# A change to a kernel

A Trainium2 kernel in raw Bass. Each change is traced through the code before it is run; then its result is given, and at the end why.

## The inputs

From the reference program:

~~~python
D_MODEL = 1024
BATCH = 1
SEQ = 512
DEPTH = 1
PLE_DIM = 256
M_HEADS = 4
M_HEAD_DIM = 128
M_WIDTH = M_HEADS * M_HEAD_DIM
M_CONV = 4
M_CHUNK = 64
DA_HEADS = 4
DA_HEAD_DIM = 64
DA_V_DIM = 2 * DA_HEAD_DIM
DA_QK_WIDTH = DA_HEADS * 2 * DA_HEAD_DIM
DA_WIDTH = DA_HEADS * DA_V_DIM
Q_BLOCK = 128
REL_BUCKETS = 32
REL_MAX_DIST = 128
D_FF = 2816
FFN_CONV = 3
N_BRANCHES = 2
EPS = 1e-6
NEG_BIG = -1e30
SPLITS = (M_WIDTH, M_WIDTH, M_WIDTH, M_WIDTH, M_HEADS, M_HEADS,
          DA_QK_WIDTH, DA_QK_WIDTH, DA_WIDTH, N_BRANCHES * D_MODEL)
IN_COLS = sum(SPLITS)
_first_inputs = first_inputs
DEPTH_2 = 2
N_MIXERS = 3
BLOCK = 128
NORM_EPS = 1e-6
SB_HEADS = 16
SB_HEAD_DIM = 64
SB_WIDTH = SB_HEADS * SB_HEAD_DIM
MLA_HEADS = 8
MLA_NOPE_DIM = 128
MLA_ROPE_DIM = 64
MLA_QK_DIM = MLA_NOPE_DIM + MLA_ROPE_DIM
MLA_V_DIM = 128
MLA_Q_RANK = 256
MLA_KV_RANK = 128
MLA_WIDTH = MLA_HEADS * MLA_V_DIM
ROPE_THETA = 10000.0
SWA_HEADS = 16
SWA_KV_HEADS = 4
SWA_HEAD_DIM = 64
H_A = 8
def setup_inputs(seed=0):
    out = dict(first_inputs(seed))
    for name, value in second_inputs(seed + 1).items():
        if name != "x":
            out[name + "_2"] = value
    for name, value in third_inputs(seed + 2).items():
        if name != "x":
            out[name + "_3"] = value
    return out
def setup_inputs(seed=0):
    import zlib
    import numpy as np
    out = dict(_drawn_inputs(seed))
    spreads = {}
    factors = {'m_conv_b': 7.518,
     'norm_ple_g': 8.0,
     'l0_norm_2': 8.0,
     'l1_norm_2': 8.0,
     'l1_q_a_norm_2': 8.0,
     'l1_kv_a_norm_2': 8.0,
     'l1_q_head_norm_2': 8.0,
     'l1_k_head_norm_2': 8.0,
     'norm_post_g_3': 23.424,
     'b_ada_3': 8.0,
     'norm_pre_g_3': 8.0,
     'sgu_ln_g_3': 6.527,
     'sgu_ln_b_3': 6.444,
     'sgu_b_3': 6.519,
     'fox_b_f_3': 3.939,
     'gnorm_a_g_3': 5.737,
     'gnorm_b_g_3': 5.94}
    for name, (base, spread) in spreads.items():
        noise = np.random.default_rng([zlib.crc32(name.encode()), seed]).standard_normal(out[name].shape)
        drawn = base * np.exp(spread * noise) if base else spread * noise
        out[name] = __import__('jax').numpy.asarray(drawn.astype(out[name].dtype))
    for name, factor in factors.items():
        out[name] = (out[name] * factor).astype(out[name].dtype)
    return out
~~~

## The kernel

This version passes the check below. Parts that the changes do not touch are left out, as marked.

~~~python
from contextlib import ExitStack
import numpy as np
import concourse.bass as bass
from concourse import mybir
F32 = mybir.dt.float32
F32R = mybir.dt.float32r
ALU = mybir.AluOpType
ACT = mybir.ActivationFunctionType
AX = mybir.AxisListType
P = 128
S = 512
D = 1024
DT = D // P
NQ = S // P
PANEL = 2048
D_FF = 2816
FT = D_FF // P
CH = FT // 2
M_HEADS, M_W, M_CONV = 4, 512, 4
DA_HEADS, DA_W, DA_D = 4, 512, 64
LAM_INIT = 0.2
REL_BUCKETS, REL_MAX_DIST = 32, 128
SB_HEADS, SB_D = 16, 64
SB_PAIRS = SB_HEADS // 2
MLA_HEADS, MLA_ROPE = 8, 64
MLA_QK = 128 + MLA_ROPE
Q_RANK, KV_RANK = 256, 128
FOX_HEADS, FOX_D = 8, 64
EPS = 1e-6
NEG = -1e30
NREL = P + S
BLK = [S - P * i for i in range(NQ)]
OFF = [0, 512, 896, 1152]
ZOFF = [0, 512, 1024, 896]
STRIPS = sum(BLK)
NADA = 36
PCOLS = dict(
# ... lines 38 to 41 left out
CCOLS = dict(ident=128, ones=128, tri=128, nots=128, neg=128, causal=128, trig=512)
NCONR = 640
def offsets(cols):
    at, out = 0, {}
    for name, n in cols.items():
        out[name] = at
        at += n
    return out, at
POFF, NPAR = offsets(PCOLS)
COFF, NCON = offsets(CCOLS)
G_IF, G_VM, G_OG, G_MQK = 0, 1, 3, 5
G_VD, G_DQK = 9, 11
G_MERGE, G_OUT1, G_FFN1 = 15, 27, 31
G_PLE = G_FFN1 + 3 * CH
G_PGATE = G_PLE + 1
G_SBV = G_PGATE + 4
G_SBG, G_SBQK, G_OUT2 = G_SBV + 4, G_SBV + 8, G_SBV + 16
G_LAT = G_OUT2 + 4
G_MLG, G_MLV, G_MLH, G_OUT3 = G_LAT + 2, G_LAT + 6, G_LAT + 7, G_LAT + 15
G_FFN2 = G_OUT3 + 4
G_U = G_FFN2 + 3 * CH
G_VG, G_FV, G_FF, G_FQK, G_OUT4 = G_U + 2, G_U + 4, G_U + 6, G_U + 7, G_U + 11
G_FFN3 = G_OUT4 + 4
NPANEL = G_FFN3 + 3 * CH
ARENA_N = 17472
def build(nc, x_in, p_in, par_in, con_in, hot_in, rows_in, sguw_in, w_in, ada_in, rel_tmp, out, stage):
    with ExitStack() as ctx:
        def sb(name, shape, dt=F32):
            return ctx.enter_context(nc.sbuf_tensor(name, shape, dt))
        sems = {}
        def sem(name):
            if name not in sems:
                sems[name] = ctx.enter_context(nc.semaphore(name))
            return sems[name]
        X = sb("X", [P, DT, S])
        HH = sb("HH", [P, DT, S], F32R)
        HL = sb("HL", [P, DT, S], F32R)
        YH = sb("YH", [P, DT, S], F32R)
        YL = sb("YL", [P, DT, S], F32R)
        WT = [sb(f"WT{i}", [P, PANEL]) for i in range(2)]
        WH = [sb(f"WH{i}", [P, PANEL], F32R) for i in range(2)]
        WL = [sb(f"WL{i}", [P, PANEL], F32R) for i in range(2)]
        PAR = sb("PAR", [P, NPAR])
        CON = sb("CON", [P, NCON])
        CONR = sb("CONR", [P, NCONR], F32R)
        LBH = sb("LBH", [P, STRIPS], F32R)
        LBL = sb("LBL", [P, STRIPS], F32R)
        MOD = sb("MOD", [P, 72])
        COLS = sb("COLS", [P, 64])
        ARENA = sb("ARENA", [P, ARENA_N])
        PS = ctx.enter_context(nc.psum_tensor("PS", [P, 8, S], F32))
        PSF = PS[:, :, :].rearrange("p b n -> p (b n)")
        def par(name, i=0, rows=slice(0, P)):
            return PAR[rows, bass.ds(POFF[name] + i, 1)]
        def con(name):
            return CON[:, COFF[name]:COFF[name] + CCOLS[name]]
        IDENT, ONES, CAUSAL, NEGM = (con(n) for n in ("ident", "ones", "causal", "neg"))
        IDENT_R, ONES_R, TRI_R, NOTS_R, NEGM_R = (CONR[:, COFF[n]:COFF[n] + P] for n in ("ident", "ones", "tri", "nots", "neg"))
        def pick(h, k):
            return CON[0:k, COFF["ident"] + h:COFF["ident"] + h + 1].to_broadcast([k, P])
        class Carve:
            def __init__(self, at=0):
                self.at = at
            def __call__(self, n):
                piece = ARENA[:, self.at:self.at + n]
                self.at += n
                assert self.at <= ARENA_N, self.at
                return piece
            def tiles(self, k, n=S):
                return self(k * n).rearrange("p (k n) -> p k n", k=k)
        a = Carve(ARENA_N - 9 * S)
        NT, NRS = a.tiles(8), a(S)
        a = Carve()
        VM, OG, QB, KB = a.tiles(NQ, M_W), a.tiles(4), a.tiles(2), a.tiles(2)
        AMB, ARG, CQ, HB = a(STRIPS), a(STRIPS), a.tiles(2), a.tiles(2)
        SQB, EGB, RSB, TB = a(S), a(S), a(S), a(S)
        LROW = [a(S) for _ in range(6)]
        a = Carve()
        VD, BT, QB_, KB_ = a.tiles(NQ, DA_W), a.tiles(4), a.tiles(2), a.tiles(2)
        SS, AJ, AT, HB_ = a.tiles(4), a.tiles(2), a.tiles(2), a.tiles(2)
        SQB_, RSB_, TB_, HOT = a(S), a(S), a(S), a(2 * NREL)
        a = Carve()
        GS, MIX, MT = a.tiles(4), a.tiles(8), a.tiles(2)
        a = Carve()
        CV, GE, GT = a.tiles(4), a.tiles(2), a.tiles(2)
        ada_at = a.at
        ADA = [a(2048) for _ in range(3)]
        PIN = a.tiles(2)
        ACC = ARENA[:, ada_at:ada_at + DT * S].rearrange("p (k n) -> p k n", k=DT)
        a = Carve()
        PPR, PSG = a.tiles(8), a.tiles(2)
        a = Carve()
        SV, SG, SQ_, SK_ = a.tiles(NQ, D), a.tiles(8), a.tiles(2), a.tiles(2)
        AZ, LB, ST = [a(STRIPS) for _ in range(2)], [a(STRIPS) for _ in range(2)], a(S)
        a = Carve()
        LV, LG, SQR = a.tiles(NQ, D), a.tiles(8), a.tiles(4)
        RAW = QKT0 = a.tiles(4)
        QKT = [QKT0, a.tiles(4)]
        RK, KBASE = a(S), a(S)
        PB, PT = a.tiles(2), a.tiles(2)
        RQ = PB[:, 0, :]
        a = Carve()
        GSQ = ARENA[:, 0:8 * S].rearrange("p (k n) -> p k n", k=8)
        UG, VGT, FV = a.tiles(4), a.tiles(NQ, 512), a.tiles(NQ, 512)
        LNB, SGW, SGB = a.tiles(2), a(1024).rearrange("p (h i) -> p h i", h=8), a(512).rearrange("p (q i) -> p q i", q=4)
        YA, YB = a.tiles(4), a.tiles(4)
        FQ, FK = a.tiles(2), a.tiles(2)
        PB_, PT_ = a.tiles(2), a.tiles(2)
        NCUM = a(S)
        STAT = a(64)
        n_panels = [G_MERGE, G_PLE, G_SBV, G_LAT, G_FFN2, NPANEL][stage]
        block = ctx.enter_context(nc.Block())
        def psb(b, rows=slice(0, P)):
            return PS[rows, b, :]
# ... lines 156 to 161 left out
            def panel(g, s):
                sp.wait_ge(sem("w_lo"), g - 1)
                sp.dma_start(WT[s][:, :], w_in[bass.ds(g, 1)].rearrange("a p n -> (a p) n")).then_inc(sem(f"w_dma{s}"), 16)
# ... lines 165 to 177 left out
            def store():
                sp.wait_ge(sem("x_final"), 1)
                sp.dma_start(out, X[:, :, :]).then_inc(sem("out_dma"), 16)
                sp.wait_ge(sem("out_dma"), 16)
            def ada(aidx, s, first=False):
                if not first:
                    sp.wait_ge(sem("ada_used"), aidx - 2)
                sp.dma_start(ADA[s], ada_in[bass.ds(aidx, 1)].rearrange("a p n -> (a p) n")).then_inc(sem(f"ada_dma{s}"), 16)
# ... lines 186 to 207 left out
        def _(pool):
            def low(g, s):
                pool.wait_ge(sem("w_hi"), g + 1)
                nc.gpsimd.tensor_tensor(WL[s][:, :], WT[s][:, :], WH[s][:, :].bitcast(F32),
                                        ALU.subtract).then_inc(sem("w_lo"), 1)
            last = n_panels
            with pool.Fori(0, last // 2) as i:
                low(2 * i, 0)
                low(2 * i + 1, 1)
            if last % 2:
                low(last - 1, 0)
        @block.tensor
        def _(pe):
            n = dict(phase=0, sq=0, h=0, pending=False)
            tiles = [0]
            def end_phase():
                n["phase"] += 1
                pe.drain().then_inc(sem("phase_end"), 1)
                pe.wait_ge(sem("phase_end"), 3 * n["phase"])
            def open_panel(g):
                pe.wait_ge(sem("w_lo"), g + 1)
                return g
            def take():
                t = tiles[0]
                tiles[0] += 1
                b = t % 2
                if t >= 2:
                    pe.wait_ge(sem(f"a_free{b}"), t // 2)
                return b
            def exact3(o, w, r, first, last):
                i0 = nc.tensor.matmul(o, w[0], r[0], start=first, stop=False, skip_group_check=True)
                nc.tensor.matmul(o, w[0], r[1], start=False, stop=False, skip_group_check=True)
                i2 = nc.tensor.matmul(o, w[1], r[0], start=False, stop=last, skip_group_check=True)
                return i0, i2
            def wtile(s, kt, ncol, k, c0, c1, base=0):
                w = lambda t: t[s][:, base + k * ncol + c0:base + k * ncol + c1]
                return w(WH), w(WL)
            def used(g, i0):
                if not (isinstance(g, int) and g == 0):
                    i0.then_inc(sem("w_used"), 1)
            def feature_tiles(g, s, kt, ncol, rh, rl, cols, base=0, first_of_panel=True, bank=None, done="a_done"):
                for j, c in enumerate(cols):
                    b = take() if bank is None else bank(j)
                    for k in range(kt):
                        if kt == DT:
                            h_tile(k)
                        i0, i2 = exact3(psb(b), wtile(s, kt, ncol, k, c, c + P, base), (rh(k), rl(k)), k == 0, k == kt - 1)
                        if first_of_panel and j == 0 and k == 0:
                            used(g, i0)
                    i2.then_inc(sem(done), 1)
# ... lines 258 to 273 left out
            def square(k):
                pe.wait_ge(sem("sq_ready"), n["sq"] + k + 1)
                i = nc.tensor.matmul(psb(3), ONES, NT[:, k, :], start=k == 0, stop=k == DT - 1, skip_group_check=True)
                if k == DT - 1:
                    i.then_inc(sem("ms_ready"), 1)
                    n["sq"] += DT
            def norm(first=0, ready=True):
                for k in range(first, DT):
                    square(k)
                if ready:
                    n["pending"] = True
            def h_tile(k):
                if n["pending"]:
                    pe.wait_ge(sem("h_ready"), n["h"] + k + 1)
                    if k == DT - 1:
                        n["pending"] = False
                        n["h"] += DT
            def panel_h(g):
                open_panel(g)
                feature_tiles(g, g % 2, 8, 256, h_hi, h_lo, (0, P))
            def v_panel(g):
                open_panel(g)
                token_tiles(g, g % 2, 8, 256, 256, (HH, HL))
            def out_gemm(g0, ready=True):
                for g in range(g0, g0 + 4):
                    open_panel(g)
                    feature_tiles(g, g % 2, 8, 256, y_hi, y_lo, (0, P))
                    if g > g0:
                        square(2 * (g - g0) - 2)
                        square(2 * (g - g0) - 1)
                norm(first=6, ready=ready)
# ... lines 305 to 440 left out
                def down(c, s, last=False):
                    g = g0 + 3 * c + 4 - (2 if last else 0)
                    open_panel(g)
                    pe.wait_ge(sem("g_ready"), down0 + c + 1)
                    for j in range(8):
                        b = 4 + j % 4
                        pe.wait_ge(sem("b_read"), b0 + 8 * c + j + 1)
                        for k in range(2):
                            i0, i2 = exact3(psb(b), wtile(s, 2, D, k, P * j, P * j + P), (YH[:, k, :], YL[:, k, :]), k == 0, k == 1)
                            if j == 0 and k == 0:
                                used(g, i0)
                        i2.then_inc(sem("b_done"), 1)
                def ada(aidx0, step=0):
                    for q in range(3):
                        s = q
                        pe.wait_ge(sem(f"ada_dma{s}"), 16 * (aidx0 // 3 + 1) if isinstance(aidx0, int) else 16 * step + 16)
                        for col in range(2):
                            for k in range(8):
                                m = nc.tensor.matmul(PS[:, 2, bass.ds(2 * (aidx0 + q) + col, 1)], ADA[s][:, 256 * k + P * col:256 * k + P * col + P],
                                                     COLS[:, 8 + k:9 + k], start=k == 0, stop=k == 7, skip_group_check=True)
                        m.then_inc(sem("ada_used"), 1)
# ... lines 462 to 500 left out
            for p in range(SB_PAIRS):
# ... lines 502 to 504 left out
                for i in (0, 1, 3, 2):
                    for e in range(2):
                        b0, r = 2 + 3 * e, slice(64 * e, 64 * e + 64)
                        z = PSF[:, S * b0 + ZOFF[i]:S * b0 + ZOFF[i] + BLK[i]]
                        nc.tensor.matmul(z, SK_[r, p % 2, P * i:P * (i + 1)], SQ_[r, p % 2, P * i:S], start=i != 3, stop=False,
                                         skip_group_check=True)
                for e in range(2):
                    for i in range(NQ):
                        o = S * (2 + 3 * e) + ZOFF[i]
                        m = nc.tensor.matmul(PSF[:, o:o + P], IDENT_R, NOTS_R, start=False, stop=False, skip_group_check=True)
                    m.then_inc(sem("z_ready"), 1)
                if p < SB_PAIRS - 1:
                    panel_h(G_SBQK + p + 1)
                for e in range(2):
# ... lines 519 to 521 left out
                    for i in range(NQ):
                        for j in range(i, NQ):
                            o = S * b0 + ZOFF[i] + P * (j - i)
                            for part in (LBH, LBL):
                                m = nc.tensor.matmul(PSF[:, o:o + BLK[j]], TRI_R if j == i else ONES_R, part[:, ZOFF[j]:ZOFF[j] + BLK[j]],
                                                     start=False, stop=j == NQ - 1 and part is LBL, skip_group_check=True)
                    m.then_inc(sem("sf_ready"), 1)
                pe.wait_ge(sem("sa_ready"), 2 * p + 2)
                for i in range(NQ):
                    for e in range(2):
                        w = 2 * p + e
                        m = nc.tensor.matmul(PS[64 * e:64 * e + 64, 2 + 3 * e, P * i:S], SV[:, i, 64 * w:64 * w + 64],
                                             AZ[e][:, ZOFF[i]:ZOFF[i] + BLK[i]], start=i == 0, stop=i == NQ - 1, skip_group_check=True)
                        if i == NQ - 1:
                            m.then_inc(sem("so_ready"), 1)
# ... lines 537 to 609 left out
            for h in range(MLA_HEADS):
                pe.wait_ge(sem("mlqk_ready"), h + 1)
                QK = QKT[h % 2]
                def score(j, o):
                    q, k = slice(P * j, P * (j + 1)), slice(0, P * (j + 1))
                    nc.tensor.matmul(o, QK[:, 0, q], QK[:, 2, k], start=True, stop=False, skip_group_check=True)
                    nc.tensor.matmul(o, QK[:, 1, q], QK[:, 3, k], start=False, stop=False, skip_group_check=True)
                    return nc.tensor.matmul(o[:, P * j:P * (j + 1)], IDENT, NEGM, start=False, stop=True, skip_group_check=True)
                def out_free():
                    if h >= 2:
                        pe.wait_ge(sem("mlo_read"), h - 1)
# ... lines 621 to 654 left out
                    def score(j, o):
                        r = slice(64 * e, 64 * e + 64)
                        nc.tensor.matmul(o, FQ[r, p % 2, P * j:P * (j + 1)], FK[r, p % 2, 0:P * (j + 1)], start=True, stop=False,
                                         skip_group_check=True)
                        nc.tensor.matmul(o, pick(w, 8), NCUM[0:8, 0:P * (j + 1)], start=False, stop=False, skip_group_check=True)
                        return nc.tensor.matmul(o[:, P * j:P * (j + 1)], IDENT, NEGM, start=False, stop=True, skip_group_check=True)
                    def out_free():
                        if p >= 2:
                            pe.wait_ge(sem("fo_read"), p - 1)
# ... lines 664 to 679 left out
        def _(act):
            n = dict(phase=0, nt=0, ms=0, att=0, x=0)
            tiles = [0]
            def end_phase():
                n["phase"] += 1
                act.drain().then_inc(sem("phase_end"), 1)
                act.wait_ge(sem("phase_end"), 3 * n["phase"])
            def f(o, i, fn, **kw):
                return nc.scalar.activation(o, i, fn, **kw)
            def high(g, s):
                act.wait_ge(sem(f"w_dma{s}"), 16 * (g // 2 + 1))
                if g >= 2:
                    act.wait_ge(sem("w_used"), g - 1)
                nc.scalar.copy(WH[s][:, :], WT[s][:, :]).then_inc(sem("w_hi"), 1)
            def next_panel(g):
                if g + 1 < n_panels:
                    high(g + 1, (g + 1) % 2)
            def take():
                t = tiles[0]
                tiles[0] += 1
                act.wait_ge(sem("a_done"), t + 1)
                return t % 2
            def skip(k):
                tiles[0] += k
            def free(i, b):
                i.then_inc(sem(f"a_free{b}"), 1)
            def squares(src, k0=0, k1=DT):
                for k in range(k0, k1):
                    if n["ms"]:
                        act.wait_ge(sem("x_new"), n["x"] + k + 1)
                    else:
                        act.wait_ge(sem(f"x_dma{k // 2}"), 16)
                    f(NT[:, k, :], src[:, k, :], ACT.Square).then_inc(sem("sq_ready"), 1)
# ... lines 713 to 728 left out
            def out_gemm(g0, src=X, **kw):
                for q in range(4):
                    next_panel(g0 + q)
                    skip(2)
                    if q:
                        squares(src, 2 * q - 2, 2 * q)
                norm(src, first=6, **kw)
            def v_panel(g, dst, c0):
                next_panel(g)
                for q in range(2):
                    b = take()
                    free(nc.scalar.copy(dst[:, 2 * q:2 * q + 2, c0:c0 + 256], PS[:, b, :].rearrange("p (t n) -> p t n", t=2)), b)
            def gate_panel(g, dst, fn):
                next_panel(g)
                for q in range(2):
                    b = take()
                    free(f(dst[q], psb(b), fn), b)
# ... lines 746 to 764 left out
            def silus(h):
                for q, dst in ((0, QB), (1, KB)):
                    act.wait_ge(sem("mcv_ready"), 2 * h + q + 1)
                    f(dst[:, h % 2, :], CQ[:, q, :], ACT.Silu).then_inc(sem("mqk_ready"), 1)
            def m_root():
                act.wait_ge(sem("mms"), n.setdefault("mms", 0) + 1)
                n["mms"] += 1
                f(RSB, psb(7), ACT.Sqrt, scale=1.0 / P, bias=par("eps")).then_inc(sem("mrs_ready"), 1)
# ... lines 773 to 799 left out
            def qk_copy(g, Q, K, w, name, scale=1.0):
                next_panel(g)
                for dst, sc in ((Q, scale), (K, 1.0)):
                    b = take()
                    f(dst[:, w % 2, :], psb(b), ACT.Copy, scale=sc).then_inc(sem(f"a_free{b}"), 1)
                act.drain().then_inc(sem(name), 2)
            def d_root():
                act.wait_ge(sem("dms"), n.setdefault("dms", 0) + 1)
                n["dms"] += 1
                c = (1.0 - LAM_INIT) ** 2
                f(RSB_, psb(7), ACT.Sqrt, scale=1.0 / (P * c), bias=par("eps_da")).then_inc(sem("drs_ready"), 1)
            def at_copy(v, j):
                act.wait_ge(sem("tr_ready"), v + 1)
                nc.scalar.copy(AT[:, j % 2, 0:P * (j + 1)], PS[:, 4 + j % 2, 0:P * (j + 1)]).then_inc(sem("at_ready"), 1)
# ... lines 814 to 850 left out
                def mid(c):
                    for q in range(2):
                        if conv:
                            act.wait_ge(sem("cv_ready"), v0 + 2 * c + q + 1)
                            f(GE[:, q, :], CV[:, 2 + q, :], ACT.Gelu_apprx_tanh).then_inc(sem("ge_ready"), 1)
                        else:
                            act.wait_ge(sem("a_done"), t0 + 4 * c + q + 1)
                            b = (t0 + q) % 2
                            free(f(GE[:, q, :], psb(b), ACT.Silu), b)
                def hi(k, gk):
                    s = gk % 2
                    act.wait_ge(sem(f"w_dma{s}"), w_base(k, gk))
                    act.wait_ge(sem("w_used"), k - 1)
                    nc.scalar.copy(WH[s][:, :], WT[s][:, :]).then_inc(sem("w_hi"), 1)
                def w_base(k, gk):
                    return 16 * (gk // 2 + 1) + (k - gk) * 8
                high(g0 + 1, (g0 + 1) % 2)
                if not conv:
                    mid(0)
                    high(g0 + 2, g0 % 2)
                else:
                    high(g0 + 2, g0 % 2)
                    mid(0)
                with act.Fori(0, (CH - 1) // 2) as i:
                    for h in range(2):
                        c = 2 * i + h
                        g = g0 + 2 + 3 * h
                        hi(g + 1 + 6 * i, g + 1)
                        if not conv:
                            mid(c + 1)
                            hi(g + 2 + 6 * i, g + 2)
                        else:
                            hi(g + 2 + 6 * i, g + 2)
                            mid(c + 1)
                        hi(g + 3 + 6 * i, g + 3)
                next_panel(g0 + 3 * CH - 1)
                tiles[0] = t0 + 4 * CH
                n["ge"] = e0 + 2 * CH
                if conv:
                    n["cv"] = v0 + 2 * CH
            f(COLS[:, 8:16], PAR[:, POFF["c"]:POFF["c"] + 8], ACT.Silu).then_inc(sem("c_ready"), 1)
            ffn(G_FFN1, True)
            if stage == 1:
                return
            next_panel(G_PLE)
            for j in range(8):
                b = take()
                free(nc.scalar.copy(PPR[:, j, :], psb(b)), b)
            norm()
            for q in range(4):
                next_panel(G_PGATE + q)
                for e in range(2):
                    k = 2 * q + e
                    b = take()
                    if k >= 2:
                        act.wait_ge(sem("pg_used"), k - 1)
                    f(PSG[:, e, :], psb(b), ACT.Sigmoid).then_inc(sem(f"a_free{b}"), 1)
                    act.drain().then_inc(sem("pg_ready"), 1)
                if q:
                    squares(X, 2 * q - 2, 2 * q)
            norm(first=6, split=False)
            if stage == 2:
                return
            norm()
            for q in range(4):
                v_panel(G_SBV + q, SV, 256 * q)
            for q in range(4):
                gate_panel(G_SBG + q, [SG[:, 2 * q, :], SG[:, 2 * q + 1, :]], ACT.Silu)
            qk_copy(G_SBQK, SQ_, SK_, 0, "sqk_ready", scale=SB_D ** -0.5)
            for p in range(SB_PAIRS):
                for e in range(2):
                    act.wait_ge(sem("saz_ready"), 2 * p + e + 1)
                    f(AZ[e], AZ[e], ACT.Exp, scale=-1.0)
                    act.drain()
                    f(AZ[e], AZ[e], ACT.Ln, bias=1.0).then_inc(sem("sln_ready"), 1)
                if p < SB_PAIRS - 1:
                    qk_copy(G_SBQK + p + 1, SQ_, SK_, p + 1, "sqk_ready", scale=SB_D ** -0.5)
                for e in range(2):
                    act.wait_ge(sem("sf_ready"), 2 * p + e + 1)
                    b0 = 2 + 3 * e
                    f(AZ[e], PSF[:, S * b0:S * b0 + STRIPS], ACT.Exp).then_inc(sem("sa_ready"), 1)
            end_phase()
            out_gemm(G_OUT2)
            if stage == 3:
                return
            def attention(w, pb, pt, scale, meanwhile=None):
                for step in range(NQ + 2):
                    if step == 2 and meanwhile:
                        meanwhile()
                    if step < NQ:
                        v = n["att"] + NQ * w + step
                        act.wait_ge(sem("nm_ready"), v + 1)
                        if NQ * w + step >= 2:
                            act.wait_ge(sem("ptr_ready"), v - 1)
                        f(pb[:, step % 2, 0:P * (step + 1)], PS[:, 2 + step % 2, 0:P * (step + 1)], ACT.Exp, scale=scale(step),
                          bias=COLS[:, 16 + step:17 + step], accum_out=COLS[:, step:step + 1]).then_inc(sem("pe_exp"), 1)
                    if step >= 2:
                        j = step - 2
                        act.wait_ge(sem("ptr_ready"), n["att"] + NQ * w + j + 1)
                        nc.scalar.copy(pt[:, j % 2, 0:P * (j + 1)], PS[:, 4 + j % 2, 0:P * (j + 1)]).then_inc(sem("pt_ready"), 1)
            for q in range(2):
                next_panel(G_LAT + q)
                for e in range(2):
                    b = take()
                    k = 2 * q + e
                    f(SQR[:, k, :], psb(b), ACT.Square)
                    free(nc.scalar.copy(RAW[:, k, :] if k < 3 else KBASE, psb(b)), b)
            act.drain().then_inc(sem("lsq_ready"), 1)
            for q in range(4):
                gate_panel(G_MLG + q, [LG[:, 2 * q, :], LG[:, 2 * q + 1, :]], ACT.Silu)
            b = take()
            free(f(RQ, psb(b), ACT.Sqrt, scale=1.0 / Q_RANK, bias=par("eps")), b)
            b = take()
            free(f(RK, psb(b), ACT.Sqrt, scale=1.0 / KV_RANK, bias=par("eps")), b)
            act.drain().then_inc(sem("lroot_ready"), 1)
            next_panel(G_MLV)
            for t in range(NQ):
                for c in range(2):
                    b = take()
                    free(nc.scalar.copy(LV[:, t, S * c:S * (c + 1)], psb(b)), b)
            def mla_head(h):
                next_panel(G_MLH + h)
                if h == 0:
                    act.wait_ge(sem("lat_ready"), 1)
                for k in range(3):
                    b = take()
                    i = f(SQR[:, k, :], psb(b), ACT.Square)
                    i.then_inc(sem("hsq_ready"), 1)
                    if k != 1:
                        free(f(QKT[h % 2][:, k, :], psb(b), ACT.Copy, scale=par("qn_g" if k == 0 else "kn_g")), b)
                b = take()
                free(f(RK, psb(b), ACT.Sqrt, scale=1.0 / MLA_QK, bias=par("eps")), b)
                b = take()
                free(f(COLS[:, 48 + 4 * (h % 2):52 + 4 * (h % 2)], PS[:, b, 0:4], ACT.Sqrt, scale=1.0 / MLA_QK, bias=par("eps")), b)
                act.drain().then_inc(sem("hroot_ready"), 1)
            mla_head(0)
            for h in range(MLA_HEADS):
                attention(h, PB, PT, lambda j: COLS[:, 56 + 4 * (h % 2) + j:57 + 4 * (h % 2) + j],
                          (lambda: mla_head(h + 1)) if h < MLA_HEADS - 1 else None)
            n["att"] = NQ * MLA_HEADS
            end_phase()
            out_gemm(G_OUT3, shift=(lambda k: MOD[:, k:k + 1]) if stage == 5 else None)
            if stage == 4:
                return
# ... lines 995 to 1039 left out
        def _(dve):
            n = dict(phase=0, root=0, hh=0, att=0)
            tiles = [0]
            ts, tt, stt = nc.vector.tensor_scalar, nc.vector.tensor_tensor, nc.vector.scalar_tensor_tensor
            def end_phase():
                n["phase"] += 1
                dve.drain().then_inc(sem("phase_end"), 1)
                dve.wait_ge(sem("phase_end"), 3 * n["phase"])
            def take():
                t = tiles[0]
                tiles[0] += 1
                dve.wait_ge(sem("a_done"), t + 1)
                return t % 2
            def skip(k):
                tiles[0] += k
            def free(i, b):
                i.then_inc(sem(f"a_free{b}"), 1)
            def root():
                n["root"] += 1
                dve.wait_ge(sem("root_ready"), n["root"])
                nc.vector.reciprocal(NRS, NRS)
                dve.drain()
            def norm(gain, shift=None):
                root()
                for k in range(DT + 1):
                    if k < DT:
                        stt(out=NT[:, k, :], in0=X[:, k, :], scalar=gain(k), in1=NRS, op0=ALU.mult, op1=ALU.mult).then_inc(sem("nt_ready"), 1)
                    if k:
                        dve.wait_ge(sem("hh_ready"), n["hh"] + k)
                        hh = HH[:, k - 1, :].bitcast(F32)
                        if shift is None:
                            i = tt(HL[:, k - 1, :], NT[:, k - 1, :], hh, ALU.subtract)
                        else:
                            i = stt(out=HL[:, k - 1, :], in0=NT[:, k - 1, :], scalar=shift(k - 1), in1=hh, op0=ALU.add, op1=ALU.subtract)
                        i.then_inc(sem("h_ready"), 1)
                n["hh"] += DT
            def new():
                dve.drain().then_inc(sem("x_new"), 1)
            def split(src, k, done=None):
                nc.vector.tensor_copy(YH[:, k, :], src)
                dve.drain()
                i = tt(YL[:, k, :], src, YH[:, k, :].bitcast(F32), ALU.subtract)
                if done:
                    i.then_inc(sem(done), 1)
            def add_out(dst, first=False):
                for k in range(8):
                    b = take()
                    if first:
                        free(nc.vector.tensor_copy(dst[:, k, :], psb(b)), b)
                    else:
                        free(tt(dst[:, k, :], psb(b), dst[:, k, :], ALU.add), b)
                    new()
            def conv(dst, b, taps, bias, w):
                ts(dst, psb(b), w(taps - 1), bias, ALU.mult, ALU.add)
                for d in range(1, taps):
                    dve.drain()
                    i = stt(out=dst[:, d:S], in0=PS[:, b, 0:S - d], scalar=w(taps - 1 - d), in1=dst[:, d:S], op0=ALU.mult, op1=ALU.add)
                return i
            def log_sigmoid_begin(z, az, name):
                stt(out=az, in0=z, scalar=-1.0, in1=z, op0=ALU.mult, op1=ALU.max).then_inc(sem(name), 1)
            dve.wait_ge(sem("in_dma"), 32)
            nc.vector.tensor_copy(CONR[:, :], CON[:, 0:NCONR]).then_inc(sem("conr_ready"), 1)
# ... lines 1102 to 1113 left out
            dve.drain()
            tt(z, z, az, ALU.subtract)
            dve.drain()
            cum, u, nm, negm = LROW[4][0:4, :], LROW[1][0:4, :], LROW[2][0:4, :], LROW[3][0:4, :]
            nc.vector.tensor_tensor_scan(cum, negm, z, 0.0, ALU.mult, ALU.add)
            dve.drain()
            tt(u, li, cum, ALU.subtract).then_inc(sem("u_ready"), 1)
            dve.drain()
            nc.vector.memset(z, 0.0)
# ... lines 1123 to 1126 left out
            dve.drain()
            tt(negm, nm, cum, ALU.subtract)
            dve.drain().then_inc(sem("u_ready"), 1)
            skip(4 + 4)
            def m_conv(h):
                for q in range(2):
                    b = take()
                    k = 4 * q + h
                    if h:
                        dve.wait_ge(sem("mqk_ready"), 2 * (h - 1) + q + 1)
                    i = conv(CQ[:, q, :], b, M_CONV, par("conv_b", k), lambda j: par("conv_w", 8 * j + k))
                    free(i, b)
                    dve.drain().then_inc(sem("mcv_ready"), 1)
            def m_finish(h):
                dve.wait_ge(sem("mrs_ready"), h + 1)
                nc.vector.reciprocal(RSB, RSB)
                dve.drain()
                stt(out=TB, in0=HB[:, h % 2, :], scalar=par("m_norm", h), in1=RSB, op0=ALU.mult, op1=ALU.mult)
                dve.drain()
                tt(TB, TB, OG[:, h, :], ALU.mult)
                dve.drain()
                split(TB, h)
                dve.drain().then_inc(sem("mfin"), 1)
            m_conv(0)
            dve.wait_ge(sem("ucol_ready"), 1)
            for h in range(M_HEADS):
# ... lines 1153 to 1156 left out
                for i in range(NQ):
# ... lines 1158 to 1161 left out
                    dve.drain()
                    stt(out=AMB[:, o:o + BLK[i]], in0=PS[:, 3 + i % 2, 0:BLK[i]], scalar=float(P) ** -0.5, in1=ARG[:, o:o + BLK[i]],
                        op0=ALU.mult, op1=ALU.mult).then_inc(sem("am_ready"), 1)
                if h < M_HEADS - 1:
# ... lines 1166 to 1169 left out
                dve.wait_ge(sem("eg_ready"), h + 1)
                stt(out=EGB, in0=psb(6), scalar=-1.0, in1=EGB, op0=ALU.mult, op1=ALU.max)
                dve.drain()
                tt(EGB, psb(6), EGB, ALU.max)
# ... lines 1174 to 1190 left out
            dve.wait_ge(sem("lame_ready"), 1)
            tt(COLS[:, 24:25], COLS[:, 26:27], COLS[:, 25:26], ALU.subtract)
            dve.drain()
            ts(COLS[:, 24:25], COLS[:, 24:25], -LAM_INIT, None, ALU.add)
            skip(4 + 8)
            dve.wait_ge(sem("bt_dma"), 16)
            def d_finish(h):
                dve.wait_ge(sem("drs_ready"), h + 1)
                nc.vector.reciprocal(RSB_, RSB_)
                dve.drain()
                stt(out=TB_, in0=HB_[:, h % 2, :], scalar=par("da_norm", h), in1=RSB_, op0=ALU.mult, op1=ALU.mult)
                dve.drain()
                split(TB_, 4 + h)
                dve.drain()
            for h in range(DA_HEADS):
                for step in range(NQ + 1):
                    if step < NQ:
                        j = step
                        w = P * (j + 1)
                        for c in range(2):
                            u = 8 * h + 2 * j + c
                            dve.wait_ge(sem("ds_ready"), u + 1)
                            bias = BT[:, h, P * j + 127::-1]
                            stt(out=SS[:, u % 4, 0:w], in0=PS[:, 2 + c, 0:w], scalar=DA_D ** -0.5, in1=bias,
                                op0=ALU.mult, op1=ALU.add).then_inc(sem("ss_done"), 1)
                            dve.drain()
# ... lines 1217 to 1219 left out
                    if step:
# ... lines 1221 to 1233 left out
                        dve.drain()
                        stt(out=AJ[:, j % 2, 0:w], in0=SS[:, (u + 1) % 4, 0:w], scalar=r1, in1=AJ[:, j % 2, 0:w],
                            op0=ALU.mult, op1=ALU.add).then_inc(sem("aj_ready"), 1)
                if h:
# ... lines 1238 to 1263 left out
            for k in range(8):
                i = tt(YL[:, k, :], MIX[:, k, :], YH[:, k, :].bitcast(F32), ALU.subtract)
            i.then_inc(sem("mix_ready"), 1)
            end_phase()
            add_out(X)
            def ffn(gain, shift, conv_on, dst):
# ... lines 1270 to 1291 left out
                def product(c):
                    if conv_on:
                        for q in range(2):
                            dve.wait_ge(sem("ge_ready"), e0 + 2 * c + q + 1)
                            tt(GT[:, q, :], CV[:, q, :], GE[:, q, :], ALU.mult)
                    dve.drain()
                    for q in range(2):
                        nc.vector.tensor_copy(YH[:, q, :], GT[:, q, :])
                    dve.drain()
                    for q in range(2):
                        i = tt(YL[:, q, :], GT[:, q, :], YH[:, q, :].bitcast(F32), ALU.subtract)
                    i.then_inc(sem("g_ready"), 1)
                def down(c, last=False):
                    for j in range(8):
                        dve.wait_ge(sem("b_done"), 8 * (down0 + c) + j + 1)
                        tt(dst[:, j, :], psb(4 + j % 4), dst[:, j, :], ALU.add).then_inc(sem("b_read"), 1)
                        if last:
                            new()
                up(0)
                product(0)
                with dve.Fori(0, (CH - 1) // 2) as i:
                    for h in range(2):
                        c = 2 * i + h
                        up(c + 1)
                        down(c)
                        product(c + 1)
                if conv_on:
                    dve.wait_ge(sem("p_dma"), 16)
                    for k in range(2):
                        nc.vector.tensor_copy(YH[:, 2 + k, :], PIN[:, k, :])
                    dve.drain()
                    for k in range(2):
                        i = tt(YL[:, 2 + k, :], PIN[:, k, :], YH[:, 2 + k, :].bitcast(F32), ALU.subtract)
                    i.then_inc(sem("p_ready"), 1)
                down(CH - 1, last=True)
                tiles[0] = t0 + 4 * CH
                n["down"] = down0 + CH
            ffn(lambda k: par("norm_ffn", k), None, True, X)
            dve.wait_ge(sem("ada_used"), NADA)
            tt(MOD[:, :], PS[:, 2, 0:72], PAR[:, POFF["b_ada"]:POFF["b_ada"] + 72], ALU.add)
            dve.drain()
            for s in range(3):
                sc, gt = MOD[:, 24 * s + 8:24 * s + 16], MOD[:, 24 * s + 16:24 * s + 24]
                stt(out=sc, in0=sc, scalar=1.0, in1=PAR[:, POFF["pre"] + 8 * s:POFF["pre"] + 8 * s + 8], op0=ALU.add, op1=ALU.mult)
                stt(out=gt, in0=gt, scalar=1.0, in1=PAR[:, POFF["post"] + 8 * s:POFF["post"] + 8 * s + 8], op0=ALU.add, op1=ALU.mult)
            dve.drain()
            for s in (0, 2):
                gt = MOD[:, 24 * s + 16:24 * s + 24]
                ts(gt, gt, 0.5, None, ALU.mult)
            if stage == 1:
                dve.drain().then_inc(sem("x_final"), 1)
                return
            norm(lambda k: par("norm_ple", k))
            skip(8 + 8)
            for k in range(8):
                dve.wait_ge(sem("pg_ready"), k + 1)
                tt(PSG[:, k % 2, :], PSG[:, k % 2, :], PPR[:, k, :], ALU.mult)
                dve.drain()
                tt(X[:, k, :], X[:, k, :], PSG[:, k % 2, :], ALU.add).then_inc(sem("pg_used"), 1)
                new()
            root()
            for k in range(DT):
                stt(out=X[:, k, :], in0=X[:, k, :], scalar=par("norm_final", k), in1=NRS, op0=ALU.mult, op1=ALU.mult)
                new()
            if stage == 2:
                dve.drain().then_inc(sem("x_final"), 1)
                return
            norm(lambda k: par("l0_norm", k))
            skip(8 + 8 + 2 * SB_PAIRS)
            for p in range(SB_PAIRS):
                for e in range(2):
                    w = 2 * p + e
                    b0 = 2 + 3 * e
                    zp = PSF[:, S * b0:S * b0 + STRIPS]
                    dve.wait_ge(sem("z_ready"), w + 1)
                    ts(LB[e], zp, -1.0, 0.0, ALU.mult, ALU.min)
                    dve.drain()
                    stt(out=AZ[e], in0=LB[e], scalar=-2.0, in1=zp, op0=ALU.mult, op1=ALU.subtract).then_inc(sem("saz_ready"), 1)
                for e in range(2):
                    w = 2 * p + e
                    dve.wait_ge(sem("sln_ready"), w + 1)
                    dve.drain()
                    tt(LB[e], LB[e], AZ[e], ALU.subtract)
                    if w:
                        dve.wait_ge(sem("sf_ready"), w)
                    dve.drain()
                    nc.vector.tensor_copy(LBH[:, :], LB[e])
                    dve.drain()
                    tt(LBL[:, :], LB[e], LBH[:, :].bitcast(F32), ALU.subtract).then_inc(sem("sl_ready"), 1)
                for e in range(2):
                    w = 2 * p + e
                    r = slice(64 * e, 64 * e + 64)
                    dve.wait_ge(sem("so_ready"), w + 1)
                    tt(ST[r, :], PS[r, 2 + 3 * e, :], SG[r, p, :], ALU.mult).then_inc(sem("so_read"), 1)
                dve.drain()
                split(ST, p, "sy_ready")
                dve.drain()
            end_phase()
            add_out(X)
            if stage == 3:
                dve.drain().then_inc(sem("x_final"), 1)
                return
            def attention(w, pb, scale, meanwhile=None):
                for step in range(NQ + 1):
                    if step == 2 and meanwhile:
                        meanwhile()
                    if step < NQ:
                        v = n["att"] + NQ * w + step
                        dve.wait_ge(sem("s_ready"), v + 1)
                        nc.vector.tensor_reduce(COLS[:, 20 + step:21 + step], PS[:, 2 + step % 2, 0:P * (step + 1)], AX.X, ALU.max)
                        dve.drain()
                        ts(COLS[:, 16 + step:17 + step], COLS[:, 20 + step:21 + step], scale(step), -1.0, ALU.mult, ALU.mult)\
                            .then_inc(sem("nm_ready"), 1)
                    if step:
                        j = step - 1
                        v = n["att"] + NQ * w + j
                        dve.wait_ge(sem("pe_exp"), v + 1)
                        nc.vector.reciprocal(COLS[:, 4 + j:5 + j], COLS[:, j:j + 1])
                        dve.drain()
                        ts(pb[:, j % 2, 0:P * (j + 1)], pb[:, j % 2, 0:P * (j + 1)], COLS[:, 4 + j:5 + j], None, ALU.mult).then_inc(sem("pn_ready"), 1)
            norm(lambda k: par("l1_norm", k))
            skip(4 + 8 + 2 + 8)
            dve.wait_ge(sem("a_done"), tiles[0] - 10)
            dve.wait_ge(sem("lroot_ready"), 1)
            nc.vector.reciprocal(RQ, RQ)
            nc.vector.reciprocal(RK, RK)
            dve.drain()
            for k in range(3):
                g = par("q_a", k) if k < 2 else par("kv_a")
                stt(out=RAW[:, k, :], in0=RAW[:, k, :], scalar=g, in1=RQ if k < 2 else RK, op0=ALU.mult, op1=ALU.mult)
            dve.drain()
            for k in range(3):
                nc.vector.tensor_copy(HH[:, k, :], RAW[:, k, :])
            dve.drain()
            for k in range(3):
                i = tt(HL[:, k, :], RAW[:, k, :], HH[:, k, :].bitcast(F32), ALU.subtract)
            TRIG = con("trig")
            stt(out=KBASE, in0=KBASE, scalar=par("kr_g"), in1=TRIG, op0=ALU.mult, op1=ALU.mult)
            dve.drain()
            up, dn = slice(0, 64), slice(64, P)
            nc.vector.tensor_copy(QKT[1][up, 0, :], KBASE[dn, :])
            nc.vector.tensor_copy(QKT[1][dn, 0, :], KBASE[up, :])
            dve.drain()
            tt(KBASE, KBASE, QKT[1][:, 0, :], ALU.add)
            dve.drain().then_inc(sem("lat_ready"), 1)
            def mla_head(h):
                QK = QKT[h % 2]
                skip(1)
                b = take()
                dve.wait_ge(sem("hsq_ready"), 3 * h + 2)
                free(stt(out=QK[:, 1, :], in0=psb(b), scalar=par("qr_g"), in1=TRIG, op0=ALU.mult, op1=ALU.mult), b)
                skip(3)
                dve.wait_ge(sem("hroot_ready"), h + 1)
# ... lines 1445 to 1467 left out
            def mod(s, kind):
                return lambda k: MOD[:, 24 * s + 8 * kind + k:24 * s + 8 * kind + k + 1]
            def post(s):
                root()
                for k in range(DT + 1):
                    if k < DT:
                        stt(out=NT[:, k, :], in0=ACC[:, k, :], scalar=mod(s, 2)(k), in1=NRS, op0=ALU.mult, op1=ALU.mult)
                    if k:
                        tt(X[:, k - 1, :], X[:, k - 1, :], NT[:, k - 1, :], ALU.add)
                    new() if k else dve.drain()
# ... lines 1478 to 1502 left out
            dve.drain()
            tt(z, z, NCUM[0:8, :], ALU.subtract)
            dve.drain()
            nc.vector.tensor_tensor_scan(NCUM[0:8, :], YB[0:8, 0, :], z, 0.0, ALU.mult, ALU.add)
# ... lines 1507 to 1512 left out
            for t in range(NQ):
                ts(VGT[:, t, :], VGT[:, t, :], STAT[:, 24 + 2 * t:25 + 2 * t], STAT[:, 44 + t:45 + t], ALU.subtract, ALU.mult)
            dve.drain()
            for t in range(NQ):
# ... lines 1517 to 1540 left out
            for q, (src, g) in enumerate(((YA, "gn_a"), (YB, "gn_b"))):
                for k in range(4):
                    stt(out=src[:, k, :], in0=src[:, k, :], scalar=par(g, k), in1=FQ[:, q, :], op0=ALU.mult, op1=ALU.mult)
            dve.drain()
            for k in range(8):
                nc.vector.tensor_copy(YH[:, k, :], (YA if k < 4 else YB)[:, k % 4, :])
            dve.drain()
            for k in range(8):
                i = tt(YL[:, k, :], (YA if k < 4 else YB)[:, k % 4, :], YH[:, k, :].bitcast(F32), ALU.subtract)
            dve.drain().then_inc(sem("gy_ready"), 1)
            end_phase()
# ... lines 1552 to 1557 left out
def pack(w, groups):
    kt = w.shape[0] // P
    out = np.zeros((len(groups), P, PANEL), np.float32)
    for n, cols in enumerate(groups):
        sub = np.zeros((kt, P, len(cols)), np.float32)
        keep = cols >= 0
        sub[:, :, keep] = w[:, cols[keep]].reshape(kt, P, -1)
        out[n, :, :kt * len(cols)] = sub.transpose(1, 0, 2).reshape(P, -1)
    return out
def cols(*spans):
    return np.concatenate([np.arange(a, b) if a >= 0 else np.full(b, -1) for a, b in spans])
def runs(start, width, count, step=None):
    return [cols((start + i * (step or width), start + i * (step or width) + width)) for i in range(count)]
def ffn_panels(first, down, chunks):
    out = [first[0], first[1]]
    for c in range(chunks - 1):
        out += [first[2 * c + 2], first[2 * c + 3], down[c]]
    return out + [down[chunks - 1]]
# ... lines 1576 to 1589 left out
    def rows2(wd):
        return [pack(wd[256 * c:256 * c + 256], runs(0, D, 1))[0] for c in range(CH)]
# ... lines 1592 to 1611 left out
    def swiglu(k):
        wg, wu = (pack(a[name][0, k], runs(0, 256, CH)) for name in ("ffn_w_gate_3", "ffn_w_up_3"))
        first = [x for c in range(CH) for x in (wg[c], wu[c])]
        return ffn_panels(first, rows2(a["ffn_w_down_3"][0, k]), CH)
# ... lines 1616 to 1626 left out
    def put(name, v):
        v = np.asarray(v).reshape(-1, P).T
        t[:, POFF[name]:POFF[name] + v.shape[1]] = v
# ... lines 1630 to 1670 left out
def broadcast_rows(a):
    t = np.zeros((P, 1536), np.float32)
    t[:, 0:512] = a["sgu_ln_g_3"]
    t[:, 512:1024] = a["sgu_ln_b_3"]
    b = a["sgu_b_3"][0].reshape(4, 2, P)
    t[0:64, 1024:] = b[:, 0].reshape(1, 512)
    t[64:128, 1024:] = b[:, 1].reshape(1, 512)
    return t
STAGE = 5
def kernel(**inputs):
# ... lines 1681 to 1697 left out
    args = [nc.dram_tensor(k, v.shape, mybir.dt.from_np(v.dtype), kind="ExternalInput").ap() for k, v in arrays.items()]
    rel_tmp = nc.dram_tensor("rel_rows", (DA_HEADS, NREL), F32).ap()
    out = nc.dram_tensor("out_fm", (P, DT, S), F32, kind="ExternalOutput").ap()
# ... lines 1701 to 1704 left out
~~~

## The check

Each version is built for the chip and then run in the instruction-level simulator with its race detector on. The run must end, and the outputs must be finite and agree with the reference within bounds. A version can fail by a data race, a semaphore race, a deadlock, NaN or inf, wrong values, a read of memory that it has not written, or a refusal by the build. The simulator fills memory that was never written with NaN and refuses most reads of bytes that still belong to an earlier tile.

## Change 1, to the kernel above

~~~diff
--- before.py
+++ after.py
@@ -919,9 +919,13 @@
             qk_copy(G_SBQK, SQ_, SK_, 0, "sqk_ready", scale=SB_D ** -0.5)
             for p in range(SB_PAIRS):
                 for e in range(2):
-                    act.wait_ge(sem("saz_ready"), 2 * p + e + 1)
+                    act.wait_ge(sem("z_ready"), 2 * p + e + 1)
+                    f(AZ[e], PSF[:, S * (2 + 3 * e):S * (2 + 3 * e) + STRIPS], ACT.Abs).then_inc(sem("saz_ready"), 1)
+                act.drain()
+                for e in range(2):
                     f(AZ[e], AZ[e], ACT.Exp, scale=-1.0)
-                    act.drain()
+                act.drain()
+                for e in range(2):
                     f(AZ[e], AZ[e], ACT.Ln, bias=1.0).then_inc(sem("sln_ready"), 1)
                 if p < SB_PAIRS - 1:
                     qk_copy(G_SBQK + p + 1, SQ_, SK_, p + 1, "sqk_ready", scale=SB_D ** -0.5)
@@ -1363,10 +1367,8 @@
                     w = 2 * p + e
                     b0 = 2 + 3 * e
                     zp = PSF[:, S * b0:S * b0 + STRIPS]
-                    dve.wait_ge(sem("z_ready"), w + 1)
+                    dve.wait_ge(sem("saz_ready"), w + 1)
                     ts(LB[e], zp, -1.0, 0.0, ALU.mult, ALU.min)
-                    dve.drain()
-                    stt(out=AZ[e], in0=LB[e], scalar=-2.0, in1=zp, op0=ALU.mult, op1=ALU.subtract).then_inc(sem("saz_ready"), 1)
                 for e in range(2):
                     w = 2 * p + e
                     dve.wait_ge(sem("sln_ready"), w + 1)
~~~

### Trace

1. The diff has two hunks.
   - ScalarE, `for p in range(SB_PAIRS)`: the wait on `saz_ready` becomes a wait on `z_ready`. A new Abs activation reads PSUM `S*b0 : S*b0+STRIPS` (b0 = 2 or 5) into `AZ[e]` and increments `saz_ready`. Exp and Ln are split into two loops with `act.drain()` between them.
   - VectorE: the wait on `z_ready` becomes a wait on `saz_ready`. The drain and the `stt` that wrote `AZ[e]` and incremented `saz_ready` go.

2. Values. The old code had LB = min(-z, 0) and AZ = -2·LB - z. For z > 0 this is 2z - z = z; for z < 0 it is -z. So AZ = |z|, and Abs gives the same. Exp(-|z|) and Ln(1+·) are unchanged, and LB = min(-z,0) - ln(1+exp(-|z|)) stays.

3. Extent. BLK = 512, 384, 256, 128, so STRIPS = 1280. With b0 = 2 the read covers columns 1024 to 2303, banks 2, 3 and half of 4; with b0 = 5, banks 5, 6 and half of 7. ZOFF = 0, 512, 1024, 896 tiles 0–511, 512–895, 1024–1279 and 896–1023, so all 1280 columns are written. The later Exp on the same engine already reads `PSF[:, S * b0:S * b0 + STRIPS]`, so the operand form is legal.

4. Semaphore counts. TensorE increments `z_ready` once per e, on the last NOTS matmul: 2p+e+1 after pair p. ScalarE waits for 2p+e+1. `saz_ready` gets one increment per Abs, and VectorE waits for w+1 = 2p+e+1. There is one producer engine and the increments are in order. `z_ready` has lost its VectorE waiter, and monotone waits remain.

5. Bank conflict between ScalarE and VectorE on e = 0? VectorE reads zp only after `saz_ready` reaches w+1, when the Abs on that bank group has completed. Abs for e = 1 reads banks 5–7 while VectorE reads 2–4, which are different banks. ScalarE then works in SBUF on AZ. Its next PSUM reads are `qk_copy` on banks 0 and 1. Closed.

6. TensorE against the readers. Could TensorE write banks 2–4 for e = 0 while Abs or `ts` reads them? After `z_ready`, TensorE runs `panel_h` into banks 0 and 1, then the LBH/LBL matmuls into b0. Lines 519 to 521 are left out; the printed `sl_ready` increment follows `ts` on VectorE, and that chain also needs `sln_ready`, which follows Abs. Whether the wait is for 2p+e+1 is unseen, but the partner increment fits it. For e = 1, NOTS matmuls into bank 5 run while Abs reads bank 2. Closed on printed lines.

7. AZ reuse. Does Abs for p+1 overwrite `AZ[e]` while anything still uses it? The readers of pair p on other engines are VectorE's `tt(LB[e], LB[e], AZ[e])`, which precedes `sl_ready`, and TensorE's so-matmuls reading `AZ[e]`. Abs for p+1 waits for `z_ready` ≥ 2(p+1)+e+1, incremented by TensorE matmuls issued after the so-matmuls of pair p; matmuls complete in order. ScalarE's own Exp into AZ was waited for through `sa_ready`. Previously VectorE waited on the same `z_ready` before writing AZ. For p = 0, AZ overlays arena used earlier; the previous phase closes with `end_phase` on three engines, and the earlier VectorE write would have relied on the same barrier. Closed.

8. Same-engine order on ScalarE. Abs, Exp, Ln: `act.drain()` sits between Abs and Exp, and another between Exp and Ln. Each is one drain covering both e. Closed. Ln to `sln_ready` to VectorE's `tt` is semaphore ordered; VectorE also waits before drain, so LB from `ts` is drained before it is read in place.

9. LB reuse on VectorE. `ts(LB[e])` of p+1 follows pair p's reads of LB[e] by `tensor_copy` and `tt`, with the end-of-pair drains between. With the drain removed, does `ts` meet a hazard? `LB[0]` and `LB[1]` are distinct, and the `dve.drain()` after `sln_ready` precedes the first read. Closed.

10. Transitive order: the NOTS write before VectorE's zp read. `z_ready` is acquired by ScalarE, then Abs increments `saz_ready`, then VectorE waits. The Abs increments only after its wait, so the chain holds. The PSUM reuse by so-matmuls into bank 2+3e after VectorE's read follows through `sl_ready`, and ScalarE's Exp through `sa_ready` ≥ 2p+2.

11. Deadlock? ScalarE now needs both `z_ready` before any Exp; TensorE issues both z groups before `panel_h`, needing nothing from this pair's ScalarE Ln. For p+1, `qk_copy` supplies `sqk_ready` before. No cycle.

12. Table function: Abs is in every activation set by the Trainium skill's ScalarE page, with |z| exact. Forecast: pass. The riskiest access is the new Abs write into AZ over pair p's matmul operands, closed by `act.wait_ge(sem("z_ready"), 2 * p + e + 1)`.

Verdict before the run: it passes the check (chance of passing: 88 in 100).

### Result

The version passed the check.

## Why change 1 passed

A near version failed with a data race:

~~~text
PsumBankConflict: PSUM bank conflict (core 0): Activation READ(PS) and the earlier DVE READ(PS) both use PSUM bank 2, partitions 0-31, and nothing orders them: the earlier instruction is DVE instruction #759 and engine Activation is only synchronized with DVE instructions through #758.
Prior Instruction I-12558 : DVE TensorScalarPtr wait:S[z_ready]>=1 out=[dt.float32@ARENA_set+12800:[[17472, 128], [1, 1280]]] in=[dt.float32@PS_set+1024:[[4096, 128], [1, 1280]], -1, 0] op0=AluOpType.mult reverse0=False op1=AluOpType.min reverse1=False apply_transpose=False is_tensor_scalar_addr=False is_scalar_tensor_tensor=False is_tensor_tensor_scan=False negate_second_output=False 
[cut]
~~~

From that version to this one:

~~~diff
--- before.py
+++ after.py
@@ -921,5 +921,5 @@
                 for e in range(2):
                     act.wait_ge(sem("z_ready"), 2 * p + e + 1)
-                    f(AZ[e], PSF[:, S * (2 + 3 * e):S * (2 + 3 * e) + STRIPS], ACT.Abs)
+                    f(AZ[e], PSF[:, S * (2 + 3 * e):S * (2 + 3 * e) + STRIPS], ACT.Abs).then_inc(sem("saz_ready"), 1)
                 act.drain()
                 for e in range(2):
@@ -1368,5 +1368,5 @@
                     b0 = 2 + 3 * e
                     zp = PSF[:, S * b0:S * b0 + STRIPS]
-                    dve.wait_ge(sem("z_ready"), w + 1)
+                    dve.wait_ge(sem("saz_ready"), w + 1)
                     ts(LB[e], zp, -1.0, 0.0, ALU.mult, ALU.min)
                 for e in range(2):
~~~

The place most likely to break is the second PSUM reader of `zp`. Both ScalarE's new Abs and VectorE's `ts` read the same 1280 columns: banks 2, 3 and half of 4 for e = 0, and 5, 6 and half of 7 for e = 1.

In the near version Abs had no increment and both engines waited only for `z_ready`. The message names the pair: the Activation read of PS and DVE #759, waiting `S[z_ready]>=1`, both on bank 2, with Activation synchronized only through #758. Two waits on one TensorE semaphore order each reader after the matmul, not the readers against each other.

Here `.then_inc(sem("saz_ready"), 1)` on Abs and `dve.wait_ge(sem("saz_ready"), w + 1)` place `ts` after Abs. Meanwhile Abs for e = 1 uses other banks. ScalarE's later Exp read of the bank group waits for `sf_ready`, whose matmuls consume the LBH/LBL that VectorE makes after `ts`; the matching wait is in left-out lines.

The rule is the Trainium skill's PSUM page: two engines on one bank and quadrant collide, reads against reads included. The message applies it. The original kernel had only VectorE read `zp` at this point, so no second reader existed.

On a chip. No chip run of this version is shown, and a pass in the simulator leaves that open.

The trace in hindsight. Step 5 decided it: it orders VectorE's read after Abs, and step 10 repeats the chain.

Step 7 is false in "the previous phase closes with end_phase on three engines": the printed ScalarE and VectorE code goes from the stage 2 return straight to `norm()` with no `end_phase()`. The closing order for p = 0 is `h_ready` from VectorE, TensorE's matmuls, then `z_ready`.

Step 12 is false in "|z| exact" as the page's word: the page lists abs with a 1 ULP budget. It also names "the new Abs write into AZ" as riskiest; the near run failed on the PSUM read.

Step 6 is false in "Closed on printed lines": the TensorE wait that it needs is not printed, since lines 519 to 521 are left out, as the step itself notes. The pass settles that doubt for the simulator only.

To carry over. When a change gives a PSUM bank a second reading engine, check that a semaphore orders the two readers against each other; a shared wait on the producer does not.
